# A change to a kernel

A Trainium2 kernel in raw Bass. Each change is traced through the code before it is run; then its result is given, and at the end why.

## The inputs

From the reference program:

~~~python
D_MODEL = 1024
BATCH = 1
SEQ = 512
DEPTH = 1
MLA_HEADS = 8
MLA_NOPE = 64
MLA_ROPE = 32
MLA_QK = MLA_NOPE + MLA_ROPE
MLA_V = 64
MLA_W = MLA_HEADS * MLA_V
MLA_Q_RANK = 256
MLA_KV_RANK = 128
ROPE_THETA = 10000.0
Q_BLOCK = 128
RWKV_HEADS = 8
RWKV_N = 64
RWKV_W = RWKV_HEADS * RWKV_N
DECAY_LORA = 64
AAA_LORA = 64
GATE_LORA = 128
MIX_W = MLA_W + RWKV_W
MLA_IN = MLA_Q_RANK + MLA_KV_RANK + MLA_ROPE
RWKV_IN = 3 * RWKV_W + DECAY_LORA + AAA_LORA + GATE_LORA
IN_W = MLA_IN + RWKV_IN
N_GROUPS = 4
EXPERTS_PER_GROUP = 8
N_EXPERTS = N_GROUPS * EXPERTS_PER_GROUP
TOP_K = 2
D_EXPERT = 256
NORM_EPS = 1e-6
LNX_EPS = 64e-5
DEPTH_2 = 2
DA_HEADS = 4
DA_QK_DIM = 64
DA_V_DIM = 2 * DA_QK_DIM
RET_HEADS = 4
RET_QK_DIM = 64
RET_V_DIM = 64
RET_CHUNK = 128
SC_WIDTH = 256
SC_GROUPS = 4
CONV_W = 3
D_FF = 2816
REL_BUCKETS = 32
REL_MAX_DIST = 128
EPS = 1e-6
N_BRANCH = 3
DA_QK_W = DA_HEADS * 2 * DA_QK_DIM
DA_V_W = DA_HEADS * DA_V_DIM
RET_QK_W = RET_HEADS * RET_QK_DIM
def setup_inputs(seed=0):
    out = dict(first_inputs(seed))
    for name, value in second_inputs(seed + 1).items():
        if name != "x":
            out[name + "_2"] = value
    return out
def setup_inputs(seed=0):
    import zlib
    import numpy as np
    out = dict(_drawn_inputs(seed))
    spreads = {}
    factors = {'g_cq': 2.941,
     'rw_w2': 2.778,
     'rw_k_k': 4.054,
     'rw_k_a': 4.206,
     'rw_lnx_g': 3.236,
     'rw_lnx_b': 3.528,
     'b_group': 4.934,
     'b_expert': 3.555,
     'b_gate_2': 8.0,
     'da_q_norm_g_2': 8.0,
     'da_k_norm_g_2': 8.0,
     'da_lambda_2': 3.966,
     'da_subln_g_2': 5.196,
     'ret_norm_g_2': 7.346,
     'sc_conv_b_2': 8.0,
     'ffn_conv_b_2': 8.0}
    for name, (base, spread) in spreads.items():
        noise = np.random.default_rng([zlib.crc32(name.encode()), seed]).standard_normal(out[name].shape)
        drawn = base * np.exp(spread * noise) if base else spread * noise
        out[name] = __import__('jax').numpy.asarray(drawn.astype(out[name].dtype))
    for name, factor in factors.items():
        out[name] = (out[name] * factor).astype(out[name].dtype)
    return out
~~~

## The kernel

This version passes the check below. Parts that the changes do not touch are left out, as marked.

~~~python
from contextlib import ExitStack
import numpy as np
import concourse.bass as bass
from concourse import mybir
F32 = mybir.dt.float32
F32R = mybir.dt.float32r
I32 = mybir.dt.int32
ALU = mybir.AluOpType
ACT = mybir.ActivationFunctionType
AX = mybir.AxisListType
P = 128
T = 512
NT = T // P
D = 1024
KD = D // P
# ... lines 16 to 19 left out
QR, KVR = 256, 128
HR, RN = 8, 64
RW = HR * RN
# ... lines 23 to 38 left out
R = 6
ARENA = 55 * 512 + 4
TPS = 8
CONST_COLS = [("ident", 128), ("ones", 128), ("blk64", 128), ("perm64", 128),
# ... lines 43 to 53 left out
def offsets(cols):
    at, out = 0, {}
    for name, n in cols:
# ... lines 57 to 61 left out
HALVES = [f"{x}{c}" for x in ("rgt", "scb", "scc", "scx") for c in range(2)]
WIN_BESIDE_HEADS = 6
# ... lines 64 to 69 stand in the diff
PRODUCTS = {"abT": ("AT", "BT"), "ab": ("BT", "AT"), "ak": ("KT", "AT"), "br": ("BT", "RT"), "kr": ("KT", "RT")}
def rwkv_prepare(c):
# ... lines 72 to 100 left out
def job_names():
# ... lines 102 to 137 left out
    for n in range(len(dunits)):
# ... lines 139 to 143 left out
        l += AMID.get(n, [])
# ... lines 145 to 153 left out
    return {"A": a, "M": m, "B": [f"cb{m_}_{NPAIR - 1}" for m_ in range(8)], "L": l, "F": f}
def build(nc, ts_, out):
# ... lines 156 to 162 stand in the diff
        base[s] = list(at)
        at = [x + times * u for x, u in zip(at, uses[s])]
    base["F"] = [0] * 8
    last_user = {"A": [f"win{m}" for m in range(18)] + [f"wo{m}" for m in range(8)],
                 "M": ["gu0"] * 8 + ["md1_0"] * 4,
                 "F": ["fg0", "fu0", "fg1", "fu1", "fd7", "fd7"],
                 "L": [f"dav{NT - 1}"] * 4 + [f"rv{NT - 1}"] * 2
# ... lines 170 to 176 left out
    n_slots = {s: len(v) for s, v in last_user.items()}
# ... lines 178 to 183 left out
    C, nC = offsets(CONST_COLS)
# ... lines 185 to 188 left out
    with ExitStack() as ctx:
        def sb(name, shape, dt=F32):
            return ctx.enter_context(nc.sbuf_tensor(name, shape, dt))
        def sem(name):
            return ctx.enter_context(nc.semaphore(name))
        X = sb("X", [P, KD, T])
        with nc.sbuf_tensor("H", [P, KD, T], F32) as H:
            pass
        H_high = sb("H_high", [P, KD, T], F32R)
        with nc.sbuf_tensor("ring", [P, R, TPS * P], F32) as ring:
            pass
        ring_low = sb("ring_low", [P, R, TPS * P], F32R)
        with nc.sbuf_tensor("early", [P, nCE + nA1 + nW1], F32) as early:
            pass
        H_low = sb("H_low", [P, KD, T], F32R)
        W_high = sb("W_high", [P, 2, TPS * P], F32R)
# ... lines 205 to 211 stand in the diff
        with nc.sbuf_tensor("arena", [P, ARENA], F32) as arena:
            pass
        arena_split = sb("arena_split", [P, ARENA], F32R)
        bank = [ctx.enter_context(nc.psum_tensor(f"bank{b}", [P, 512], F32)) for b in range(8)]
# ... lines 216 to 219 left out
        bank_full = [sem(f"bank_full{b}") for b in range(8)]
        bank_free = [sem(f"bank_free{b}") for b in range(8)]
        slot_full = [sem(f"slot_full{r}") for r in range(R)]
# ... lines 223 to 230 stand in the diff
        posts = {}
        ended = []
        def ev(name):
            if name not in events:
                events[name] = sem(name)
            return events[name]
        def cc(name, p=slice(0, P), n=None):
            o, w = C[name] if name in C else CE[name]
            return (cst if name in C else early)[p, o:o + (n or w)]
        def par(t, tab, name, i=0, n=1, p=slice(0, P)):
# ... lines 241 to 244 left out
        class Engine:
            def __init__(self, eng, name):
                self.e, self.name = eng, name
                self.sec, self.l = "A", 0
                self.chain, self.n = (sem(f"{name}_chain"), 0) if name in ("dve", "act", "pool") else (None, 0)
# ... lines 250 to 259 stand in the diff
            def taken(self, job):
                b, n = self.use(job)
                return FREE[JOB[job][0]][b], n + 1 + (JOB[job][0] == "F")
            def emptied(self, job):
# ... lines 264 to 278 stand in the diff
            def chained(self):
                self.n += 1
                return self.chain
            def restart(self):
                self.e.wait_ge(self.chain, self.n)
# ... lines 284 to 290 stand in the diff
        def ts(o, a, s1, s2, op0, op1=None):
            return V.tensor_scalar(o, a, s1, s2, op0, op1) if op1 is not None else V.tensor_scalar(o, a, s1, None, op0)
        def stt(o, a, s, b, op0, op1):
            return V.scalar_tensor_tensor(out=o, in0=a, scalar=s, in1=b, op0=op0, op1=op1)
        def act_(o, i, f, bias=0.0, scale=1.0, accum=None):
            if f == ACT.Copy:
                return S.activation(o, i, f)
            kw = {} if accum is None else {"accum_out": accum}
            if isinstance(bias, float) and bias != 0.0:
                bias = small[0:o.shape[0], BIAS[bias]:BIAS[bias] + 1]
            return S.activation(o, i, f, bias=bias, scale=scale, **kw)
# ... lines 302 to 305 left out
        def log_of(sc, o, ps, eps, scale=1.0):
# ... lines 307 to 310 left out
        def tiles4(ap):
            return ap.rearrange("p (n w) -> p n w", n=4)
# ... lines 313 to 318 stand in the diff
        Q1, K1 = ch(m0 + 3072, 8), ch(m0 + 3072 + 4096, 8)
        o_ = m0 + 3072 + 8192
        VT1, PT1, S1, TM = ch(o_, 4), ch(o_ + 2048, 4), ch(o_ + 4096, 2), ch(o_ + 5120, 6)
# ... lines 322 to 327 stand in the diff
        names = ["LW", "A", "KK", "KP", "B", "SQ", "RS", "L", "EL", "ENL", "ELX", "YS", "GL", "GS", "GR"]
        names += [f"{n}{q}" for q in range(2) for n in ("RT", "TKV", "TKB", "TKK", "TI", "MB", "MR", "KV", "RD", "BON", "G")]
        W = {n: arena[:, m0 + 512 * i:m0 + 512 * (i + 1)] for i, n in enumerate(names)}
        for i, n in enumerate(("ST", "US")):
            W[n] = arena[:, m0 + 512 * len(names) + 128 * i:m0 + 512 * len(names) + 128 * i + 128]
        for q in range(2):
            W[f"DC{q}"] = arena[:, 27968 + 8 * q:27976 + 8 * q]
        W.update(YB=W["LW"], MT=W["LW"], TT=W["A"], TKA=W["KK"], KH=W["KK"], KT=W["KP"], BT=W["B"], XX=W["SQ"], MK=W["RS"],
                 BH=W["ENL"], AT=W["ELX"])
        halves_ = [slice(0, 64), slice(64, 128)]
        def blk(hh, i_):
            return slice(256 * hh + 64 * i_, 256 * hh + 64 * i_ + 64)
# ... lines 340 to 345 left out
        def weights(pe, s, sec="A", it=0):
            g = slot0[sec] + s
            r = g % R
            n = g // R + 1
            if sec != "A":
                n = n + pe.l * (n_slots[sec] // R)
            pe.e.wait_ge(slot_full[r], 16 * n)
            return ring[:, r, :].rearrange("p (k n) -> p k n", k=TPS)
        mm = nc.tensor.matmul
        SPARE_OUT, SPARE_HALF = arena[:, 26944:27968], arena[:, 26432:26944]
        def out_weights(pe, m, half=False):
# ... lines 357 to 360 left out
            pe.e.wait_ge(slot_full[s % R], 16 * (s // R + 1))
            return (SPARE_OUT if m == 6 else ring[:, s % R, :]).rearrange("p (k n) -> p k n", k=TPS)
        def latent_half(pe, m, ks):
            w = out_weights(pe, m, True)
            if ks[0] == 0:
# ... lines 366 to 368 left out
            for k in ks:
                i = mm(bank_of(f"wp{m}")[:, :], w[:, k, :], H[:, k, :], start=k == 0, stop=k == 3)
            if ks[-1] == 3:
                i.then_inc(pe.fills(f"wp{m}"), 1)
        def pe_A(pe):
# ... lines 374 to 393 stand in the diff
            mm(bank_of("ssq1")[:, :], cc("ones"), Q1[:, 0, :], start=True, stop=True).then_inc(pe.fills("ssq1"), 1)
            for m in range(1, 4):
                project(m)
            ps = bank_of("cqss")
            for c in range(2):
                pe.e.wait_ge(*pe.nth("cqsq", c + 1))
                i = mm(ps[:, :], cc("ones"), TM[:, c, :], start=c == 0, stop=c == 1)
            i.then_inc(pe.fills("cqss"), 1)
            ps = bank_of("ckvss")
            pe.e.wait_ge(*pe.nth("cqsq", 3))
            mm(ps[:, :], cc("ones"), TM[:, 2, :], start=True, stop=True).then_inc(pe.fills("ckvss"), 1)
# ... lines 405 to 409 left out
            for i_ in range(NT):
                pe.e.wait_ge(*pe.emptied(f"vm{i_}"))
                ps = bank_of(f"vm{i_}")
                mm(ps[:, :], CQ[:, 2, i_ * P:(i_ + 1) * P], uv, start=True, stop=True).then_inc(pe.fills(f"vm{i_}"), 1)
            pe.e.wait_ge(*pe.emptied("krp"))
            pe.e.wait_ge(*pe.nth("kev", 1))
            mm(bank_of("krp")[0:QK, :], cc("perm96", slice(0, QK), QK), KG[0:QK, :], start=True, stop=True).then_inc(pe.fills("krp"), 1)
            for h in range(HM):
# ... lines 418 to 424 left out
                mm(ps[0:NOPE, :], par(w1, W1, "uk", h * NOPE, NOPE), CQ[:, 2, :], start=True, stop=True).then_inc(pe.fills(f"k{h}"), 1)
                if h < WIN_BESIDE_HEADS:
                    project(6 + h, range(0, 4))
                for j, x in enumerate("qk"):
# ... lines 429 to 432 left out
                    mm(ps[0:QK, :], cc("ones", slice(0, QK), QK), TM[0:QK, j, :], start=True, stop=True).then_inc(pe.fills(f"{x}ss{h}"), 1)
# ... lines 434 to 447 left out
            def turn(n):
# ... lines 449 to 513 left out
            for i_ in range(NT):
                for x in range(2):
# ... lines 516 to 520 left out
                    for c in range(4):
                        i = nc.tensor.transpose(ps[:, c * P:(c + 1) * P], H[:, 4 * x + c, i_ * P:(i_ + 1) * P], ident)
                    i.then_inc(pe.fills(job), 1)
            pe.e.wait_ge(*pe.emptied("ssq2"))
# ... lines 525 to 531 stand in the diff
                for j in range(min(i_ + 1, NT)):
                    i = mm(ps[:, i_ * NE:(i_ + 1) * NE], BEFORE if j == i_ else cc("ones"), mask[:, j, :],
# ... lines 534 to 697 left out
        def act_A(sc):
            e = sc.e
            for c in range(KD):
                if c % 4 == 0:
                    e.wait_ge(ev(f"x_in{c // 4}"), 16 if c else 32)
                act_(Q1[:, c, :], X[:, c, :], ACT.Square).then_inc(sc.tells("sq1"), 1)
            log_exp_tables()
            sc.e.wait_ge(*sc.filled("ssq1"))
            ps = bank_of("ssq1")
            sc.e.wait_ge(*sc.nth("columns", 3))
# ... lines 708 to 714 stand in the diff
                sc.e.wait_ge(*sc.nth("angles", n + 1))
                act_(o[0:QK, 0, :], o[0:QK, 0, :], ACT.Sin).then_inc(sc.tells("sines"), 1)
            log_exp_tables()
            def feature_out(m):
                sc.e.wait_ge(*sc.filled(f"win{m}"))
                ps = bank_of(f"win{m}")
                act_(RAW[:, {4: 12, 5: 13}.get(m, m - 6), 1:513], ps[:, :], ACT.Copy).then_inc(sc.takes(f"win{m}"), 1)
            for j, (x, n, k) in enumerate((("cqss", QR, 3), ("ckvss", KVR, 4))):
                sc.e.wait_ge(*sc.filled(x))
                ps = bank_of(x)
# ... lines 725 to 732 stand in the diff
                act_(VT1[:, i_, :], ps[:, :], ACT.Copy).then_inc(sc.takes(f"vm{i_}"), 1)
            for h in range(HM):
                for j, x in enumerate("qk"):
# ... lines 736 to 739 left out
                    act_(TM[0:w, j, :], (Q1 if x == "q" else K1)[0:w, h, :], ACT.Square).then_inc(sc.tells("qksq"), 1)
                for j, x in enumerate("qk"):
# ... lines 742 to 744 left out
                        sc.e.wait_ge(*sc.nth("qkn", 3 * h - 2 + 2 * j))
                    log_of(sc, TM[0:QK, 2 + j, :], ps[0:QK, :], EPS, 1.0 / QK)
# ... lines 747 to 753 stand in the diff
                s = SU[n % 4][:, 0:w]
                act_(s, s, ACT.Exp, bias=unit_col("neg", n), accum=unit_col("sum", n)).then_inc(sc.tells("mexp"), 1)
# ... lines 756 to 762 stand in the diff
                sc.e.wait_ge(*sc.taken(f"mo{c}"))
                act_(TM[:, c, :], OM[c], ACT.Square).then_inc(sc.tells("mosq"), 1)
            sc.e.wait_ge(*sc.filled("moss"))
            ps = bank_of("moss")
            log_of(sc, TM[:, 4, :], ps[:, :], EPS, 1.0 / 512)
            sc.e.wait_ge(sc.chain, sc.n)
            inverse_root(TM[:, 4, :]).then_inc(sc.takes("moss"), 1)
# ... lines 770 to 774 left out
            def scaled(c):
                act_(H[:, c, :], X[:, c, :], ACT.Identity, scale=par(p1, A1, "g_ffn", c)).then_inc(sc.tells("h2"), 1)
            for c in range(KD):
                sc.e.wait_ge(*sc.taken(f"wo{c}"))
                act_(SQ2[:, c, :] if c else R2, X[:, c, :], ACT.Square).then_inc(sc.tells("sq2"), 1)
# ... lines 780 to 797 left out
            act_(FIRST_ROWS[:, 512:1024], bank_of("px1")[:, :], ACT.Copy).then_inc(sc.takes("px1"), 1)
# ... lines 799 to 815 left out
        def rwkv_act(sc, part, c, n):
# ... lines 817 to 848 left out
            elif part == "keyed":
                sc.e.wait_ge(*sc.filled(f"rwk{c}"))
                act_(W[f"KV{q}"], bank_of(f"rwk{c}")[:, :], ACT.Copy).then_inc(sc.takes(f"rwk{c}"), 1)
            elif part == "read":
                rd = W[f"RD{q}"].rearrange("p (n x w) -> p n x w", n=NT, x=2)
                for pp in range(2):
                    sc.e.wait_ge(*sc.filled(f"rta{c}_{pp}"))
                    act_(rd[:, :, pp, :], bank_of(f"rta{c}_{pp}")[:, 0:256].rearrange("p (n w) -> p n w", n=NT), ACT.Copy).then_inc(sc.takes(f"rta{c}_{pp}"), 1)
            elif part == "state":
# ... lines 858 to 860 left out
                act_(W["YS"][:, tk(n)], bank_of(f"cy{c}_{n}")[:, 0:64], ACT.Copy).then_inc(sc.takes(f"cy{c}_{n}"), 1)
            elif part == "mean":
                sc.e.wait_ge(*sc.taken(f"gm{c}"))
                act_(W["GS"], W["GL"], ACT.Square).then_inc(sc.tells("gnsq"), 1)
# ... lines 865 to 871 left out
        def dve_A(dv):
# ... lines 873 to 876 left out
            for c in range(KD):
                if c % 4 == 0:
                    e.wait_ge(ev(f"x_in{c // 4}"), 16 if c else 32)
                ts(K1[:, c, :], X[:, c, :], par(p1, A1, "g_mix", c), None, ALU.mult).then_inc(dv.tells("h1"), 1)
            for c in range(1, KD):
# ... lines 882 to 884 left out
                tt(Q1[:, 0, :], Q1[:, 0, :], Q1[:, c, :], ALU.add).then_inc(dv.chained() if c < KD - 1 else dv.tells("h1"), 1)
            def latent_out(m):
                dv.e.wait_ge(*dv.filled(f"win{m}"))
                dv.e.wait_ge(*dv.taken("ssq1"))
# ... lines 889 to 895 stand in the diff
            pos = PT1[0:QK, 0, :].bitcast(I32)
            ang, kf, r = PT1[0:QK, 1, :], PT1[0:QK, 2, :], PT1[0:QK, 3, :]
            V.tensor_copy(ang, pos).then_inc(dv.chained(), 1); dv.e.wait_ge(dv.chain, dv.n)
            ts(ang, ang, cc("inv_freq", slice(0, QK)), None, ALU.mult).then_inc(dv.chained(), 1); dv.e.wait_ge(dv.chain, dv.n)
# ... lines 900 to 911 left out
            dv.e.wait_ge(*dv.filled("win3"))
            tt(KR[64:96, 0, :], bank_of("win3")[64:96, :], TM[64:96, 5, :], ALU.mult).then_inc(dv.takes("win3"), 1)
            dv.e.wait_ge(*dv.taken("win3"))
            V.memset(KG[0:64, :], 0.0).then_inc(dv.chained(), 1); dv.e.wait_ge(dv.chain, dv.n)
            ts(KG[64:96, :], KR[64:96, 0, :], par(p1, A1, "g_kn", p=slice(64, 96)), None, ALU.mult).then_inc(dv.tells("kev"), 1)
            for x, ks, t, g in (("cqss", (0, 1), 3, "g_cq"), ("ckvss", (2,), 4, "g_ckv")):
                dv.e.wait_ge(*dv.taken(x))
                for k in ks:
                    stt(CQ[:, k, :], CQ[:, k, :], par(p1, A1, g, k if k < 2 else 0), TM[:, t, :], ALU.mult, ALU.mult).then_inc(dv.tells("cqn"), 1)
            tt(TM[64:96, 1, :], KR[64:96, 0, :], KR[64:96, 0, :], ALU.mult).then_inc(dv.tells("kev"), 1)
# ... lines 922 to 925 left out
            dv.e.wait_ge(*dv.taken("krp"))
            tt(KROT, KROT, PT1[64:96, 3, :], ALU.add).then_inc(dv.chained(), 1); dv.e.wait_ge(dv.chain, dv.n)
# ... lines 928 to 933 stand in the diff
                V.tensor_copy(K1[0:NOPE, h, :], ps[0:NOPE, :]).then_inc(dv.takes(f"k{h}"), 1)
                dst = Q1[0:QK, h, :]
                dv.e.wait_ge(*dv.taken(f"qss{h}"))
                dv.e.wait_ge(*dv.taken(f"q{h}"))
                stt(dst, dst, par(p1, A1, "g_qn", p=slice(0, QK)), TM[0:QK, 2, :], ALU.mult, ALU.mult).then_inc(dv.tells("qkn"), 1)
                dv.e.wait_ge(*dv.taken(f"kss{h}"))
                dv.e.wait_ge(*dv.taken(f"k{h}"))
                stt(K1[0:NOPE, h, :], K1[0:NOPE, h, :], par(p1, A1, "g_kn", p=slice(0, NOPE)), TM[0:NOPE, 3, :], ALU.mult, ALU.mult).then_inc(dv.tells("qkn"), 1)
                tt(K1[NOPE:QK, h, :], KROT, TM[64:96, 3, :], ALU.mult).then_inc(dv.tells("qkn"), 1)
                dv.e.wait_ge(*dv.filled(f"qp{h}"))
                tt(TM[0:QK, 4, :], bank_of(f"qp{h}")[0:QK, :], SIN[0:QK, 0, :], ALU.mult).then_inc(dv.takes(f"qp{h}"), 1)
# ... lines 945 to 947 left out
                tt(dst, dst, TM[0:QK, 4, :], ALU.add).then_inc(dv.tells("qkrot"), 1)
            for n in range(len(units1)):
# ... lines 950 to 952 left out
                if n % 2 and SHIFT_ORDER[n // 2] is not None:
                    c = SHIFT_ORDER[n // 2]
                    dv.e.wait_ge(*dv.taken(f"win{ {12: 4, 13: 5}.get(c, c + 6)}"))
                    tt(TM[:, c % 2, :], RAW[:, c, 0:512], RAW[:, c, 1:513], ALU.subtract).then_inc(dv.chained(), 1); dv.e.wait_ge(dv.chain, dv.n)
                    stt(RAW[:, c, 1:513], TM[:, c % 2, :], par(p1, A1, "mu", c), RAW[:, c, 1:513], ALU.mult, ALU.add).then_inc(dv.tells("shifted"), 1)
# ... lines 958 to 961 left out
            for c in range(4):
                stt(H[:, c, :], OM[c], par(p1, A1, "g_mla_out", c), TM[:, 4, :], ALU.mult, ALU.mult).then_inc(dv.tells("mla_out"), 1)
# ... lines 964 to 1029 left out
                V.tensor_tensor_scan(w["L"], cc("scan_keep"), w["LW"], 0.0, ALU.mult, ALU.add).then_inc(dv.tells("scan"), 1)
# ... lines 1031 to 1142 left out
        PLACED = [H_low[:, 4 + j, :] for j in range(2)]
        ROW_WEIGHT, ROW_INDEX = small[:, 16:16 + NPAIR], small[:, 32:32 + NPAIR]
        BEFORE = arena[:, rt0 - P:rt0]
# ... lines 1146 to 1313 left out
        def act_M(sc):
# ... lines 1315 to 1317 left out
            for p in range(NPAIR):
# ... lines 1319 to 1332 left out
                for n in range(2):
                    sc.e.wait_ge(*sc.filled(f"md{n}_{p}"))
                    act_(Y_HIGH[:, n, :], bank_of(f"md{n}_{p}")[:, :], ACT.Copy).then_inc(sc.tells("y_high"), 1)
        def dve_M(dv):
            dv.sec = "M"
            dv.restart()
            for p in range(NPAIR):
# ... lines 1340 to 1353 left out
                row, placed = ROW_INDEX[:, p:p + 1], PLACED[p % 2]
                ts(placed, ROW_OF[0], row, None, ALU.is_equal).then_inc(dv.chained(), 1); dv.e.wait_ge(dv.chain, dv.n)
                stt(placed, ROW_OF[1], row, placed.bitcast(F32), ALU.is_equal, ALU.add).then_inc(dv.tells("placed"), 1)
# ... lines 1357 to 1364 left out
                for n in range(2):
                    dv.e.wait_ge(*dv.nth("y_high", 2 * p + n + 1))
                    dv.e.wait_ge(*dv.filled(f"md{n}_{p}"))
                    tt(Y_LOW[:, n, :], bank_of(f"md{n}_{p}")[:, :], Y_HIGH[:, n, :].bitcast(F32), ALU.subtract).then_inc(dv.takes(f"md{n}_{p}"), 1)
        def combined(dv, p):
            for m in range(8):
                dv.e.wait_ge(*dv.filled(f"cb{m}_{p}"))
# ... lines 1372 to 1377 stand in the diff
            po.e.wait_ge(*po.nth("weights", 1))
            for n in range(2 * NT):
                rows = RT("to_row")[:, n:n + 1].bitcast(I32)
                nc.gpsimd.indirect_dma_start(sorted_w, bass.IndirectOffsetOnAxis(ap=rows, axis=0), RT("weight")[:, n:n + 1], None).then_inc(ev("weights_sorted"), 16)
            po.e.wait_ge(*po.nth("to_row", 1))
            for i_ in range(NT):
                po.e.wait_ge(*po.taken(f"ht{i_}_1"))
                po.e.wait_ge(*po.taken(f"ht{i_}_0"))
# ... lines 1386 to 1388 left out
        def pool_L(po):
            po.sec = "L"
            def split_low(s):
                slot = (slot0["L"] + s) % R
                if s - 1 in VECTOR_SLOTS:
                    po.e.wait_ge(*po.nth("w_split", s))
                po.e.wait_ge(*po.nth("w_high", s + 1))
                return G.tensor_tensor(ring_low[:, slot, :], ring[:, slot, :], W_high[:, s % 2, :].bitcast(F32), ALU.subtract)
            split_low(0).then_inc(ev("w_split"), 1)
            for l in range(L2):
                po.l = l
                for s in range(1, n_slots["L"] + (l < L2 - 1)):
                    if s not in VECTOR_SLOTS:
                        split_low(s).then_inc(po.tells("w_split"), 1)
                    if 0 <= s - HALF_SLOT - 2 < len(HALVES):
                        job = HALVES[s - HALF_SLOT - 2]
                        c = int(job[3])
                        half = {"rgt": RG[:, c, :], "scb": SCB[:, c, :], "scc": TL[:, 3 + c, :], "scx": SCX[:, c, 2:514]}[job[0:3]]
                        if job == HALVES[0]:
                            po.e.wait_ge(*po.taken("ssq3"))
                        po.e.wait_ge(*po.taken(job))
                        G.tensor_tensor(half, half, ROOT[:, :], ALU.mult).then_inc(po.tells("Lscaled"), 1)
# ... lines 1411 to 1452 left out
        def act_F(sc):
            with sc.e.Fori(0, NE) as l:
                sc.l = l
                for k in range(2):
                    sc.e.wait_ge(*sc.filled(f"fg{k}"))
# ... lines 1458 to 1464 stand in the diff
                tt(H[:, c, :], H[:, c, :], R2, ALU.mult).then_inc(dv.tells("f_rows"), 1)
# ... lines 1466 to 1484 left out
        def sp_F(sp):
# ... lines 1486 to 1490 left out
            for s in range(RF):
                e.dma_start(FRING[:, s, :, :], stream[at0["M"] + s].rearrange("p (k n) -> p k n", k=TPS)).then_inc(dense_slot_full[s], 16)
            e.dma_start(CBF[:, 0, :], scratch[0:1, :].to_broadcast([P, T])).then_inc(ev("comb_row"), 16)
            with e.Fori(0, NE - 1) as l:
                sp.l = l
                for s in range(RF):
                    sp.e.wait_ge(*sp.filled(last_user["F"][s]))
# ... lines 1498 to 1501 left out
                    e.dma_start(FRING[:, s, :, :], src.rearrange("p (k n) -> p k n", k=TPS)).then_inc(dense_slot_full[s], 16)
        c_ = lambda i, n=1: ch(512 * i, n)
        QL, KL, DAV, RQL, RKL, RV, RG, SCB = c_(0, 4), c_(4, 4), c_(8, 4), c_(12, 2), c_(14, 2), c_(16, 2), c_(18, 2), c_(20, 2)
        RVt = arena[:, 512 * 16:512 * 18].rearrange("p (n w) -> p n w", n=NT)
        BIASB = c_(22, 4)
        SCX = arena[:, 512 * 26:512 * 26 + 1032].rearrange("p (n w) -> p n w", n=2)
# ... lines 1508 to 1518 left out
        TL = c_(49, 6)
# ... lines 1520 to 1566 left out
        def pe_L(pe):
            pe.sec = "L"
            e = pe.e
            for l in range(L2):
# ... lines 1571 to 1585 left out
                for x, w_, per in (("dav", 512, 2), ("rv", 256, 4)):
# ... lines 1587 to 1589 left out
                    for k in range(KD):
                        if k % per == 0:
                            wh, wl = split_weights(per)
# ... lines 1593 to 1614 left out
                def chunk(job, first=False):
                    wh, wl = split_weights(TPS)
# ... lines 1617 to 1646 left out
                def turn(n):
# ... lines 1648 to 1666 left out
                for n, (h, i_) in enumerate(dunits):
# ... lines 1668 to 1676 left out
                    if n % 2 == 0:
                        wh, wl = split_weights(TPS)
# ... lines 1679 to 1725 left out
                for m in range(8):
# ... lines 1727 to 1729 left out
                    wh, wl = split_weights(TPS)
# ... lines 1731 to 1736 left out
                for m in range(8):
                    wh, wl = split_weights(TPS)
# ... lines 1739 to 1748 left out
                for m in range(8):
                    pe.e.wait_ge(*pe.emptied(f"fo{m}"))
                    ps = bank_of(f"fo{m}")
                    for k in range(KF):
                        t_ = m * KF + k
                        if t_ % TPS == 0:
                            s = n_slots["L"] - KF + t_ // TPS
                            wh, wl = split_weights(TPS)
# ... lines 1757 to 1762 left out
                        if t_ % TPS == TPS - 1 and ends_inside(s):
                            i.then_inc(pe.tells("w_used"), 1)
                    i.then_inc(pe.fills(f"fo{m}"), 1)
        def act_L(sc):
            sc.sec = "L"
            e = sc.e
            sc.restart()
            e.wait_ge(slot_full[slot0["L"] % R], 16 * (slot0["L"] // R + 1))
            act_(W_high[:, 0, :], ring[:, slot0["L"] % R, :], ACT.Copy).then_inc(ev("w_high"), 1)
            sc.e.wait_ge(*sc.nth("x_ready", 1))
            e.wait_ge(ev("comb_stored"), 16)
            e.wait_ge(ev("g_next"), 16)
# ... lines 1775 to 1781 stand in the diff
                sc.e.wait_ge(*sc.nth("x_ready", 1))
                e.dma_start(p2[:, :], ts_["p2"][bass.ds(l, 1)].rearrange("a p n -> (a p) n")).then_inc(ev("p2_in"), 16)
                if l < L2 - 1:
                    sc.e.wait_ge(*sc.nth("Lh", KD))
                    e.dma_start(G_NEXT, ts_["p2"][l + 1][:, 0:KD]).then_inc(ev("g_next"), 16)
                next_slot, inside = iter(range(1 + (l > 0), n_slots["L"] + 2 * (l < L2 - 1))), iter(range(1, 25))
                def split_high(n):
                    for _ in range(n):
                        s = next(next_slot)
                        g = slot0["L"] + s
                        sc.e.wait_ge(slot_full[g % R], 16 * (g // R + 1 + l * (n_slots["L"] // R)))
                        if s == n_slots["L"] + 1:
                            sc.e.wait_ge(*sc.filled("fo7"))
                        elif s >= 2:
                            job = last_user["L"][s - 2]
                            if ends_inside(s - 2):
                                sc.e.wait_ge(*sc.nth("w_used", next(inside)))
                            else:
                                sc.e.wait_ge(*sc.filled(job))
                        act_(W_high[:, s % 2, :], ring[:, g % R, :], ACT.Copy).then_inc(sc.tells("w_high"), 1)
# ... lines 1802 to 1900 left out
                for c in range(KD):
# ... lines 1902 to 1904 left out
                    act_(H_high[:, c, :], X[:, c, :], ACT.Identity, scale=q2("g_ffn", c)).then_inc(sc.tells("Lhh"), 1)
                    act_(SQL[:, c, :], X[:, c, :], ACT.Square).then_inc(sc.tells("Lsq"), 1)
# ... lines 1907 to 1923 left out
                else:
                    split = 2
                    e.wait_ge(ev("g_next"), 32 + l * 16)
                    for m in range(8):
# ... lines 1928 to 1931 left out
                        act_(H_high[:, m, :], X[:, m, :], ACT.Identity, scale=G_NEXT[:, m:m + 1]).then_inc(sc.tells("Lhh"), 1)
                        act_(square_of(m), X[:, m, :], ACT.Square).then_inc(sc.tells("Lsq"), 1)
# ... lines 1934 to 1937 left out
        def turned_L(sc, n):
# ... lines 1939 to 1941 left out
            if i_ == 0 and h >= 2:
                sc.e.wait_ge(*sc.filled(f"do{h - 2}"))
# ... lines 1944 to 1956 stand in the diff
                    sq = tt(ACC, ACC, square_of(c), ALU.add)
                    if c < KD - 1:
# ... lines 1959 to 1962 left out
            for l in range(L2):
# ... lines 1964 to 1968 left out
                dv.e.wait_ge(*dv.nth("Lh", KD))
# ... lines 1970 to 2145 left out
                for k in range(KF):
# ... lines 2147 to 2166 left out
                    tt(low, t, high.bitcast(F32), ALU.subtract).then_inc(dv.tells("Lhid"), 1)
                for m in range(8):
# ... lines 2169 to 2176 left out
                    dv.e.wait_ge(*dv.nth("Lhh", 2 * KD + m + 1))
                    stt(H_low[:, m, :], X[:, m, :], G_NEXT[:, m:m + 1], H_high[:, m, :].bitcast(F32), ALU.mult, ALU.subtract).then_inc(dv.tells("Lh"), 1)
# ... lines 2179 to 2183 left out
                        else:
                            sq.then_inc(dv.tells("Lsum"), 1)
# ... lines 2186 to 2192 stand in the diff
            for x in range(2):
                e.dma_start(X[:, 4 * x:4 * x + 4, :], ts_["x"][:, 4 * x:4 * x + 4, :]).then_inc(ev(f"x_in{x}"), 16)
            def fill(s, sec, at_=None):
                r = (slot0[sec] + s) % R
                src = stream[at0[sec] + s] if at_ is None else \
                    stream[bass.ds(at_ + (at0[sec] + s), 1)].rearrange("a p n -> (a p) n")
                e.dma_start(ring[:, r, :], src).then_inc(slot_full[r], 16)
# ... lines 2200 to 2207 left out
            def expert_slots(at_, s, n):
# ... lines 2209 to 2211 left out
                return stream[bass.ds(at_ * RM + (at0["M"] + s), n)].rearrange("a p n -> p a n")
            CLEARED_AT, CLEARED_ROWS = (11, 13, 15, 17), ROWS // 4
            n_in = n_slots["A"] - 8
            for s in range(n_in + R):
                if s >= R:
                    sp.e.wait_ge(*sp.filled(last_user["A"][s - R]))
                fill(s, "A")
                if s == 0:
                    e.dma_start(cst[:, 0:MATRICES], ts_["consts"][:, 0:MATRICES]).then_inc(ev("matrices_in"), 16)
                if s == 1:
# ... lines 2222 to 2229 stand in the diff
                        e.dma_start(sorted_w.rearrange("(n w) a -> n (w a)", w=D), ts_["zero_row"].to_broadcast([(ROWS + 2 * T) // D, D])).then_inc(ev("rows_cleared"), 16)
                    e.dma_start(sorted_x[part:part + CLEARED_ROWS, :], ts_["zero_row"].to_broadcast([CLEARED_ROWS, D])).then_inc(ev("rows_cleared"), 16)
            sp.e.wait_ge(*sp.nth("mla_out", 4))
            e.wait_ge(slot_full[0], 16 * 4)
# ... lines 2234 to 2240 stand in the diff
            fill_down(0)
            fill_gates(1, 1)
            sp.e.wait_ge(*sp.filled("wo5"))
            e.dma_start(ring[:, 4:6, :], expert_slots(1, 4, 2)).then_inc(ev("ring_down"), 16)
            sp.e.wait_ge(*sp.filled("wo7"))
            e.dma_start(ring[:, 0:4, :], expert_slots(2, 0, 4)).then_inc(ev("ring_gates"), 16)
# ... lines 2247 to 2252 left out
            sp.sec = "M"
            for p in range(NPAIR - 1):
# ... lines 2255 to 2260 left out
                    e.dma_start(XG[1 - j], sorted_x[(p + 3) * P:(p + 4) * P, :]).then_inc(ev(f"rows_in{1 - j}"), 16)
                sp.e.wait_ge(*sp.filled(f"md1_{p}"))
# ... lines 2263 to 2268 stand in the diff
            nl = n_slots["L"]
            for l in range(L2 - 1):
                sp.l = l
                for s in range(R, nl):
                    sp.e.wait_ge(*sp.filled(last_user["L"][s - R]))
                    fill(s, "L", l * nl)
                for s in range(R):
                    sp.e.wait_ge(*sp.filled(last_user["L"][nl - R + s]))
                    fill(s, "L", (l + 1) * nl)
            sp.l = L2 - 1
            for s in range(R, nl):
                sp.e.wait_ge(*sp.filled(last_user["L"][s - R]))
# ... lines 2281 to 2299 left out
        def _(eng):
            sc = Engine(eng, "act")
            eng.dma_start(arena[0:QK, o_ + 2048:o_ + 2048 + 512].bitcast(I32), ts_["positions"].to_broadcast([QK, T])).then_inc(ev("pos_in"), 16)
# ... lines 2303 to 2305 left out
            dense(sc, act_F)
            act_L(sc)
# ... lines 2308 to 2313 stand in the diff
        def _(eng):
            dv = Engine(eng, "dve")
# ... lines 2316 to 2320 left out
            dve_L(dv)
        assert sorted(set(ended)) == sorted((j, x) for j in JOB for x in ("free", "full")), \
# ... lines 2323 to 2328 stand in the diff
def shape_constants(cols):
# ... lines 2330 to 2380 left out
def kernel(**a):
# ... lines 2382 to 2384 left out
    def cols(v):
# ... lines 2386 to 2402 left out
    win = np.concatenate([w[:, 0:QR + KVR], kr, feat[:, 3 * RW:3 * RW + P], feat[:, 3 * RW + P:], feat[:, 0:3 * RW]], 1)
# ... lines 2404 to 2410 left out
        dq, dk, dv, rq, rk, rv, rg, sb_, sc_, sx, gt = (w[:, o[i]:o[i + 1]] for i in range(11))
# ... lines 2412 to 2469 left out
~~~

## The check

Each version is built for the chip and then run in the instruction-level simulator with its race detector on. The run must end, and the outputs must be finite and agree with the reference within bounds. A version can fail by a data race, a semaphore race, a deadlock, NaN or inf, wrong values, a read of memory that it has not written, or a refusal by the build. The simulator fills memory that was never written with NaN and refuses most reads of bytes that still belong to an earlier tile.

## Change 1, to the kernel above

~~~diff
--- before.py
+++ after.py
@@ -64,6 +64,7 @@
 WIN_BESIDE_UNITS = {5 * j + i: (12 + j, ks) for j in range(6) for i, ks in enumerate((range(0, 3), range(3, 6), range(6, 8)))}
 SHIFT_ORDER = [0, 1, 2, 3, 4, 5, 12, 13, 6, 7, 8, 9, None, 10, None, 11]
 AHEAD = 2
+BANKS = {"A": 8, "M": 8, "B": 8, "L": 8, "F": 4}
 def ends_pair(unit):
     return unit[0] % 2 == 1 and unit[1] == NT - 1
 LEVELS = (2, 4, 8, 16, 32)
@@ -156,7 +157,7 @@
     jobs = job_names()
     JOB = {name: (sec, n) for sec, names in jobs.items() for n, name in enumerate(names)}
     assert len(JOB) == sum(map(len, jobs.values()))
-    uses = {s: [len(range(b, len(jobs[s]), 8)) for b in range(8)] for s in jobs}
+    uses = {s: [len(range(b, len(jobs[s]), BANKS[s])) for b in range(BANKS[s])] for s in jobs}
     base, at = {}, [0] * 8
     TIMES = {"A": 1, "M": 1, "B": 1, "L": L2}
     for s, times in TIMES.items():
@@ -205,7 +206,9 @@
         assert nCE + nA1 + nW1 == KD * T + 2 * TPS * P
         p1 = early[:, nCE:nCE + nA1]
         w1 = early[:, nCE + nA1:nCE + nA1 + nW1]
-        cst = sb("cst", [P, nC])
+        with nc.sbuf_tensor("cst", [P, nC], F32) as cst:
+            pass
+        cst_split = sb("cst_split", [P, nC], F32R)
         p2 = sb("p2", [P, nA2])
         small = sb("small", [P, 64])
         ROOT = sb("root", [P, T])
@@ -223,8 +226,8 @@
         gates_full = [[sem(f"gates_full{j}_{x}") for x in range(2)] for j in range(2)]
         down_full = [sem(f"down_full{x}") for x in range(2)]
         dense_slot_full = [sem(f"dense_slot_full{r}") for r in range(RF)]
-        dense_bank_full = [sem(f"dense_bank_full{b}") for b in range(8)]
-        dense_bank_free = [sem(f"dense_bank_free{b}") for b in range(8)]
+        dense_bank_full = [sem(f"dense_bank_full{b}") for b in range(BANKS["F"])]
+        dense_bank_free = [sem(f"dense_bank_free{b}") for b in range(BANKS["F"])]
         FULL = {x: dense_bank_full if x == "F" else bank_full for x in jobs}
         FREE = {x: dense_bank_free if x == "F" else bank_free for x in jobs}
         events = {}
@@ -250,10 +253,10 @@
             def use(self, job):
                 s, n = JOB[job]
                 assert s == self.sec or self.sec != "A", (job, self.sec)
-                b = n % 8
+                turn, b = divmod(n, BANKS[s])
                 if s == self.sec:
-                    return b, base[s][b] + n // 8 + self.l * uses[s][b]
-                return b, base[s][b] + n // 8 + (TIMES[s] - 1) * uses[s][b]
+                    return b, base[s][b] + turn + self.l * uses[s][b]
+                return b, base[s][b] + turn + (TIMES[s] - 1) * uses[s][b]
             def filled(self, job):
                 b, n = self.use(job)
                 return FULL[JOB[job][0]][b], n + 1
@@ -264,15 +267,16 @@
                 b, n = self.use(job)
                 return FREE[JOB[job][0]][b], n + (JOB[job][0] == "F")
             def nth(self, name, n=1):
+                n += IN_FIRST_STAGE.get(name, 0) if self.sec == "L" else 0
                 return ev(name), n + self.l * PER[name] if name in PER else n
             def landed(self, name):
                 return ev(name), 16 + self.l * 16
             def fills(self, job):
                 ended.append((job, "full"))
-                return FULL[JOB[job][0]][JOB[job][1] % 8]
+                return FULL[JOB[job][0]][JOB[job][1] % BANKS[JOB[job][0]]]
             def takes(self, job):
                 ended.append((job, "free"))
-                return FREE[JOB[job][0]][JOB[job][1] % 8]
+                return FREE[JOB[job][0]][JOB[job][1] % BANKS[JOB[job][0]]]
             def tells(self, name):
                 posts[name] = posts.get(name, 0) + 1
                 return ev(name)
@@ -284,7 +288,7 @@
                 self.e.sem_clear(self.chain)
                 self.n = 0
         def bank_of(job):
-            return bank[JOB[job][1] % 8]
+            return bank[JOB[job][1] % BANKS[JOB[job][0]]]
         V, S, G = nc.vector, nc.scalar, nc.gpsimd
         def tt(o, a, b, op):
             return V.tensor_tensor(o, a, b, op)
@@ -313,6 +317,7 @@
         def over4(ap):
             return ap.unsqueeze(1).to_broadcast([ap.shape[0], 4, 128])
         RS_ = 516
+        MATRICES = C["ret_decay"][0]
         RAW = arena[:, 0:14 * RS_].rearrange("p (n w) -> p n w", n=14)
         m0 = 14 * RS_ + 8
         CQ, KR, COS, SIN = ch(m0, 3), ch(m0 + 1536), ch(m0 + 2048), ch(m0 + 2560)
@@ -322,6 +327,10 @@
         SU = [S1[:, 0, :], S1[:, 1, :], COS[:, 0, :], SIN[:, 0, :]]
         OM = [Q1[:, 2 * p, :] for p in range(4)]
         KG, KROT = PT1[:, 1, :], PT1[64:96, 2, :]
+        SPLIT_HIGH = arena_split[:, 26688:27712].rearrange("p (j n) -> p j n", j=2)
+        SPLIT_LOW = [cst_split[:, MATRICES + 512 * k:MATRICES + 512 * k + 512] for k in range(6)]
+        SPLIT_LOW += [arena_split[:, 11 * RS_ + 1:11 * RS_ + 513], arena_split[:, o_ + 5120 + 5 * 512:o_ + 5120 + 6 * 512]]
+        FIRST_SPLIT, HALF = 4, 4
         def unit_col(kind, n):
             at_ = 16 + 4 * ("max", "neg", "sum", "inv").index(kind) + n % 4
             return small[:, at_:at_ + 1]
@@ -374,20 +383,37 @@
             e = pe.e
             def project(m, ks=range(KD)):
                 if ks[0] == 0:
-                    weights(pe, m)
+                    if m < FIRST_SPLIT:
+                        weights(pe, m)
                     if m >= 5:
                         pe.e.wait_ge(*pe.emptied(f"win{m}"))
-                w = ring[:, m % R, :].rearrange("p (k n) -> p k n", k=TPS)
                 ps = bank_of(f"win{m}")
-                o = ps[64:96, :] if m == 3 else ps[:, :]
-                for k in ks:
-                    if m == 0:
-                        pe.e.wait_ge(*pe.nth("h1", k + 1))
-                    if m == 4:
-                        pe.e.wait_ge(*pe.nth("h1", KD + 1 + k + 1))
-                    i = mm(o, w[:, k, 0:32] if m == 3 else w[:, k, :], K1[:, k, :] if m < 4 else H[:, k, :], start=k == 0, stop=k == KD - 1)
+                if m >= FIRST_SPLIT:
+                    i = project_split(m, ks, ps)
+                else:
+                    w = ring[:, m % R, :].rearrange("p (k n) -> p k n", k=TPS)
+                    o = ps[64:96, :] if m == 3 else ps[:, :]
+                    for k in ks:
+                        if m == 0:
+                            pe.e.wait_ge(*pe.nth("h1", k + 1))
+                        i = mm(o, w[:, k, 0:32] if m == 3 else w[:, k, :], K1[:, k, :], start=k == 0, stop=k == KD - 1)
                 if ks[-1] == KD - 1:
                     i.then_inc(pe.fills(f"win{m}"), 1)
+            def project_split(m, ks, ps):
+                wl = ring_low[:, m % R, :].rearrange("p (k n) -> p k n", k=TPS)
+                for k in ks:
+                    half = 2 * (m - FIRST_SPLIT) + k // HALF
+                    wh = SPLIT_HIGH[:, half % 2, :].rearrange("p (k n) -> p k n", k=HALF)[:, k % HALF, :]
+                    if k % HALF == 0:
+                        pe.e.wait_ge(*pe.nth("w_split", half + 1))
+                    if m == FIRST_SPLIT:
+                        pe.e.wait_ge(*pe.nth("Lh", k + 1))
+                    mm(ps[:, :], wh, H_high[:, k, :], start=k == 0, stop=False)
+                    mm(ps[:, :], wh, SPLIT_LOW[k], start=False, stop=False)
+                    i = mm(ps[:, :], wl[:, k, :], H_high[:, k, :], start=False, stop=k == KD - 1)
+                    if k == HALF - 1:
+                        i.then_inc(pe.tells("a_half"), 1)
+                return i
             project(0)
             e.wait_ge(ev("matrices_in"), 16)
             pe.e.wait_ge(*pe.nth("h1", KD + 1))
@@ -525,7 +551,7 @@
             mm(bank_of("ssq2")[:, :], cc("ones"), R2, start=True, stop=True).then_inc(pe.fills("ssq2"), 1)
             pe.e.wait_ge(*pe.emptied("pos"))
             ps = bank_of("pos")
-            e.wait_ge(ev("tables_in"), 32)
+            e.wait_ge(ev("before_in"), 16)
             pe.e.wait_ge(*pe.nth("mask", 1))
             mask = RT("mask").rearrange("p (n e) -> p n e", n=NT)
             for i_ in range(NT + 1):
@@ -708,7 +734,27 @@
             log_of(sc, TM[:, 5, :], ps[:, :], EPS, 1.0 / D)
             sc.e.wait_ge(sc.chain, sc.n)
             inverse_root(TM[:, 5, :]).then_inc(sc.takes("ssq1"), 1)
-            for m in range(3):
+            def split_rows(ks):
+                for k in ks:
+                    sc.e.wait_ge(*sc.nth("h1", KD + 1 + k + 1))
+                    act_(H_high[:, k, :], Q1[:, k, :], ACT.Copy).then_inc(sc.tells("Lhh"), 1)
+            def split_high(half):
+                m = FIRST_SPLIT + half // 2
+                if m >= n_in_slots:
+                    return
+                sc.e.wait_ge(slot_full[m % R], 16 * (m // R + 1))
+                if half >= 2:
+                    sc.e.wait_ge(*sc.filled(f"win{m - 1}")) if half % 2 else sc.e.wait_ge(*sc.nth("a_half", half // 2))
+                cols = slice(512 * (half % 2), 512 * (half % 2) + 512)
+                act_(SPLIT_HIGH[:, half % 2, :], ring[:, m % R, cols], ACT.Copy).then_inc(sc.tells("w_high"), 1)
+            n_in_slots = n_slots["A"] - 8
+            split_high(0)
+            split_high(1)
+            split_rows(range(0, 4))
+            sc.e.wait_ge(*sc.taken("win0"))
+            act_(TM[:, 0, :], CQ[:, 0, :], ACT.Square).then_inc(sc.tells("cqsq"), 1)
+            split_rows(range(4, KD))
+            for m in range(1, 3):
                 sc.e.wait_ge(*sc.taken(f"win{m}"))
                 act_(TM[:, m, :], CQ[:, m, :], ACT.Square).then_inc(sc.tells("cqsq"), 1)
             for n, o in enumerate((COS, SIN)):
@@ -725,8 +771,12 @@
                 log_of(sc, TM[:, k, :], ps[:, :], EPS, 1.0 / n)
                 sc.e.wait_ge(sc.chain, sc.n)
                 inverse_root(TM[:, k, :]).then_inc(sc.takes(x), 1)
+            split_high(2)
             feature_out(4)
+            split_high(3)
+            split_high(4)
             feature_out(5)
+            split_high(5)
             for i_ in range(NT):
                 sc.e.wait_ge(*sc.filled(f"vm{i_}"))
                 ps = bank_of(f"vm{i_}")
@@ -747,7 +797,9 @@
                     sc.e.wait_ge(sc.chain, sc.n)
                     inverse_root(TM[0:QK, 2 + j, :]).then_inc(sc.takes(f"{x}ss{h}"), 1)
                 if h < WIN_BESIDE_HEADS:
+                    split_high(2 * (h + 3))
                     feature_out(6 + h)
+                    split_high(2 * (h + 3) + 1)
             for n, (h, i_) in enumerate(units1):
                 sc.e.wait_ge(*sc.nth("mmax", n + 1))
                 w = (i_ + 1) * P
@@ -756,7 +808,10 @@
                 if n >= AHEAD:
                     mla_turned(sc, n - AHEAD)
                 if n in WIN_BESIDE_UNITS and WIN_BESIDE_UNITS[n][1][-1] == KD - 1:
-                    feature_out(WIN_BESIDE_UNITS[n][0])
+                    m = WIN_BESIDE_UNITS[n][0]
+                    split_high(2 * (m - FIRST_SPLIT + 1))
+                    feature_out(m)
+                    split_high(2 * (m - FIRST_SPLIT + 1) + 1)
             for n in range(len(units1) - AHEAD, len(units1)):
                 mla_turned(sc, n)
             for c in range(4):
@@ -889,7 +944,9 @@
                 tt(CQ[:, m, :], bank_of(f"win{m}")[:, :], TM[:, 5, :], ALU.mult).then_inc(dv.takes(f"win{m}"), 1)
             latent_out(0)
             for c in range(KD):
-                tt(H[:, c, :], K1[:, c, :], TM[:, 5, :], ALU.mult).then_inc(dv.tells("h1"), 1)
+                if c == 0:
+                    dv.e.wait_ge(*dv.filled("ssq1"))
+                tt(Q1[:, c, :], K1[:, c, :], TM[:, 5, :], ALU.mult).then_inc(dv.tells("h1"), 1)
             latent_out(1)
             e.wait_ge(ev("pos_in"), 16)
             e.wait_ge(ev("early_in"), 16)
@@ -928,6 +985,8 @@
             for h in range(HM):
                 dv.e.wait_ge(*dv.filled(f"q{h}"))
                 ps = bank_of(f"q{h}")
+                if h == 0:
+                    dv.e.wait_ge(*dv.nth("Lh", KD))
                 V.tensor_copy(Q1[0:QK, h, :], ps[0:QK, :]).then_inc(dv.takes(f"q{h}"), 1)
                 dv.e.wait_ge(*dv.filled(f"k{h}"))
                 ps = bank_of(f"k{h}")
@@ -1372,6 +1431,21 @@
                 if p:
                     dv.e.wait_ge(*dv.taken(f"cb{m}_{p - 1}"))
                 tt(X[:, m, :], X[:, m, :], bank_of(f"cb{m}_{p}")[:, :], ALU.add).then_inc(dv.takes(f"cb{m}_{p}"), 1)
+        def pool_A(po):
+            def split_low(half):
+                m, cols = FIRST_SPLIT + half // 2, slice(512 * (half % 2), 512 * (half % 2) + 512)
+                po.e.wait_ge(*po.nth("w_high", half + 1))
+                G.tensor_tensor(ring_low[:, m % R, cols], ring[:, m % R, cols], SPLIT_HIGH[:, half % 2, :].bitcast(F32), ALU.subtract).then_inc(po.tells("w_split"), 1)
+            split_low(0)
+            split_low(1)
+            for k in range(KD):
+                po.e.wait_ge(*po.nth("Lhh", k + 1))
+                if k == KD - 1:
+                    po.e.wait_ge(*po.taken("win3"))
+                row = arena_split[:, m0 + 3072 + 512 * k:m0 + 3584 + 512 * k].bitcast(F32)
+                G.tensor_tensor(SPLIT_LOW[k], row, H_high[:, k, :].bitcast(F32), ALU.subtract).then_inc(po.tells("Lh"), 1)
+            for half in range(2, 2 * (n_slots["A"] - 8 - FIRST_SPLIT)):
+                split_low(half)
         def pool_all(po):
             e = po.e
             e.wait_ge(ev("rows_cleared"), 5 * 16)
@@ -1458,7 +1532,7 @@
                     ps = bank_of(f"fg{k}")
                     act_(TGF[:, k, :], ps[:, :], ACT.Tanh, scale=0.5).then_inc(sc.tells("f_tanh"), 1)
         def dve_F(dv):
-            for b in range(8):
+            for b in range(BANKS["F"]):
                 V.memset(arena[:, 8704 + b:8705 + b], 0.0).then_inc(dense_bank_free[b], 1)
             dv.e.wait_ge(*dv.taken("ssq2"))
             for c in range(KD):
@@ -1775,7 +1849,7 @@
             for c in range(KD):
                 act_(H_high[:, c, :], X[:, c, :], ACT.Identity, scale=G_NEXT[:, c:c + 1]).then_inc(ev("Lhh"), 1)
                 if c >= 3:
-                    e.wait_ge(ev("Lh"), c)
+                    e.wait_ge(*sc.nth("Lh", c))
                 act_(square_of(c), X[:, c, :], ACT.Square).then_inc(ev("Lsq"), 1)
             for l in range(L2):
                 sc.l = l
@@ -1944,13 +2018,13 @@
             act_(PTL[h % 2][:, 0:i_ + 1, i_ * P:(i_ + 1) * P],
                          ps[:, 0:(i_ + 1) * P].rearrange("p (n w) -> p n w", n=i_ + 1), ACT.Copy).then_inc(sc.takes(f"dt{h}_{i_}"), 1)
         def dve_L(dv):
-            dv.e.wait_ge(ev("tables_in"), 32)
+            dv.e.wait_ge(ev("tables_in"), 16)
             dv.sec = "L"
             e = dv.e
             dv.restart()
             st = lambda ins: (ins.then_inc(dv.chained(), 1), dv.e.wait_ge(dv.chain, dv.n))
             for c in range(KD):
-                e.wait_ge(ev("Lhh"), c + 1)
+                e.wait_ge(*dv.nth("Lhh", c + 1))
                 stt(H_low[:, c, :], X[:, c, :], G_NEXT[:, c:c + 1], H_high[:, c, :].bitcast(F32), ALU.mult, ALU.subtract).then_inc(ev("Lh"), 1)
                 e.wait_ge(ev("Lsq"), c + 1)
                 if c:
@@ -2186,7 +2260,6 @@
                 dv.restart()
             dv.l = 0
         stream = ts_["stream"]
-        MATRICES = C["ret_decay"][0]
         def sp_all(sp):
             e = sp.e
             e.dma_start(p1, ts_["p1"][:, nCE:nCE + nA1]).then_inc(ev("x_in0"), 16)
@@ -2222,8 +2295,6 @@
                     e.dma_start(early[:, 0:nCE], ts_["p1"][:, 0:nCE]).then_inc(ev("early_in"), 16)
                 if s == 3:
                     e.dma_start(w1, ts_["w1"]).then_inc(ev("w1_in"), 16)
-                if s == 5:
-                    e.dma_start(cst[:, MATRICES:nC], ts_["consts"][:, MATRICES:nC]).then_inc(ev("tables_in"), 16)
                 if s in CLEARED_AT:
                     part = CLEARED_AT.index(s) * CLEARED_ROWS
                     if part == 0:
@@ -2234,7 +2305,7 @@
             e.dma_start(SPARE_OUT, stream[at0["A"] + 24]).then_inc(slot_full[0], 16)
             e.dma_start(SPARE_HALF, stream[at0["A"] + 25][:, 0:512]).then_inc(ev("half_in"), 16)
             sp.e.wait_ge(*sp.nth("rw_out", 4))
-            e.dma_start(BEFORE, ts_["before"]).then_inc(ev("tables_in"), 16)
+            e.dma_start(BEFORE, ts_["before"]).then_inc(ev("before_in"), 16)
             fill_gates(0, 0)
             sp.e.wait_ge(*sp.filled("wo1"))
             fill(25, "A")
@@ -2263,6 +2334,7 @@
                 fill_down(p + 1)
             for s in range(R):
                 fill(s, "L")
+            e.dma_start(cst[:, MATRICES:nC], ts_["consts"][:, MATRICES:nC]).then_inc(ev("tables_in"), 16)
             sp.sec, sp.l = "B", 0
             dense(sp, sp_F)
             sp.sec = "L"
@@ -2308,6 +2380,7 @@
         @block.gpsimd
         def _(eng):
             po = Engine(eng, "pool")
+            pool_A(po)
             pool_all(po)
             pool_L(po)
         @block.vector
@@ -2323,6 +2396,7 @@
             (set((j, x) for j in JOB for x in ("free", "full")) ^ set(ended), len(ended))
         for n, per in PER.items():
             assert posts.get(n, 0) in (per, L2 * per) or n in ("x_ready", "w_high", "w_split", "Lsq", "Lhh", "Lsum", "Lh"), (n, posts.get(n), per)
+IN_FIRST_STAGE = {"w_high": 28, "w_split": 28, "Lhh": 8, "Lh": 8}
 PER = {"w_used": 24, "w_high": 132, "w_split": 132, "Lbr": 8, "Lhid": 22, "f_tanh": 2, "f_comb": 2, "x_ready": 1, "Lsq": 16, "Lhh": 16, "Lsum": 2, "Lscaled": 8, "Lgt": 24, "Lh": 16, "Lqsq": 8, "Lqkn": 8, "Lrot": 4, "Lrgt": 2, "Llam": 1,
        "Llexp": 1, "Lrsq": 2, "Lmax": 32, "Lexp": 32, "Lprob": 16, "Losq": 4, "Ly": 8,
        "Lfc": 22, "Lconv": 22, "Lft": 22, "Lgpad": 1, "Lbgate": 1}
~~~

### Trace

1. Hunks in order.
- `BANKS` gives section F four banks. `uses`, `use`, `fills`, `takes`, `bank_of` and the dense semaphore lists follow it.
- `cst` becomes an alias pair with `cst_split` (F32R).
- `nth` adds `IN_FIRST_STAGE` in section L.
- `MATRICES` moves up. `SPLIT_HIGH`, `SPLIT_LOW`, `FIRST_SPLIT` and `HALF` are new.
- `project` for m >= 4 becomes `project_split`, three F32R products, with new semaphore `a_half`.
- The position matmuls wait on `before_in` 16.
- act_A gains `split_rows` and `split_high`.
- dve_A writes h to Q1 and waits for `ssq1` and for `Lh` 8.
- `pool_A` is new.
- dve_F presets four banks.
- Waits at the start of section L go through `nth`, and `tables_in` drops to 16.
- The table DMA moves to after the L fills.

2. Addresses. RS_ = 516, so m0 = 7232 and Q1 starts at 10304. o_ = 7232+3072+8192 = 18496, and TM is 23616..26688. `SPLIT_HIGH` is 26688..27712, starting where TM ends. The rwkv names are 37*512 = 18944 columns, ending at 26176; ST and US end at 26432; DC starts at 27968. SPARE_HALF (26432..26944) and SPARE_OUT (26944..27968) overlap. Their DMAs follow `sp.nth("mla_out", 4)`. ScalarE passes `feature_out(17)` before the `moss` chain that mla_out needs, so all readers are done.

3. Do the SPLIT_LOW rows collide? Row 6 is 11*516+1 = 5677..6189, which is RAW[:, 11, 1:513]. `feature_out(17)` writes it after `filled("win17")`, when the last matmul has read it. Row 7 is 23616+2560 = TM[:, 5]. Pool waits `taken("win3")` before k = 7, and win3 is the last printed reader of the inverse norm. Printed head code uses TM 0 to 4; lines 945-947 are left out. Rows 0..5 lie in cst from MATRICES, 3072 columns; whether nC reaches that far is in left-out lines.

4. Q1. Squares are summed into Q1[:, 0], which PE reads for ssq1. DVE overwrites it after `filled("ssq1")`, and `latent_out(0)` already waits for `taken("ssq1")`. h1 counts: 8 rows, 1 sum, then 8, so `nth("h1", KD + 1 + k + 1)` is 10 for k = 0 and 17 for k = 7. Pool's `row` at m0+3072+512k is Q1[:, k]. Head 0's copy into Q1 waits for Lh 8, which implies Pool and, through Lhh, ScalarE have read every row.

5. Split weights, first trip. `split_high(0)`: m = 4, `slot_full[4]` >= 16, columns 0..512, w_high 1. Pool writes ring_low slot 4, columns 0..512, w_split 1. PE at k = 0 waits for w_split 1 and Lh 1. At k = 4 half is 1 and it waits for w_split 2. The ring wait dropped from PE is carried DMA, ScalarE, Pool, PE. HALF*128 = 512 agrees with the views.

6. Can SPLIT_HIGH be overwritten too early? Half 2 (m = 5) waits for a_half 1, posted at k = 3 of win4. PE had waited for w_split 1, so Pool's read is done as well. Half 3 waits for `filled("win4")`. Middle, half 18 (m = 13): a_half 9, which is win12's first half, posted in `range(3, 6)`. `slot_full[1]` >= 48 needs fill 13, which needs win7. Last: half 27 belongs to win17; half 28 gives m = 18 = 26-8 and returns. Pool stops at 2*(18-4) = 28. Refills of a ring slot wait for the win job that consumed Pool's low part, so that reuse is ordered too.

7. Is there a cycle? ScalarE does halves 0 and 1, rows 0..3, the win0 square, then rows 4..7, asking DVE only for win0 and h rows, both issued early. Pool's k = 7 needs win3 taken, which needs PE's project(3), ahead of the cq norms. Half 2 stands before `feature_out(4)` and needs only win4's first half. Half 3 follows it and feeds win5's second half. Head h makes half 2(h+3) before `feature_out(6 + h)` and the odd one after, so PE in head h+1 has both. Units continue: n = 2 makes halves 18 and 19, used from n = 5. DVE's Lh wait in head 0 depends, of DVE's own work, only on earlier work. No cycle appears in the printed lines.

8. Pool previously started at `rows_cleared`; pool_A goes first and asks only for stage-one events. Its operands are all SBUF, and subtract on GpSimd into F32R is the operation pool_L already uses. H_high aliases H; H is next written by mla_out, after win17.

9. Shared counters. Halves: 28 for w_high and w_split; rows: 8 for Lhh and Lh. These equal `IN_FIRST_STAGE`. In L, Pool's first wait is w_high 29, ScalarE waits for Lh c+8, and DVE for Lhh 9 onwards. `nth` also adds `self.l * PER`. Is l zero in the prologue? act_L already uses `sc.nth("x_ready", 1)` there, which needs l = 0 after act_F; the reset for DVE is in the left-out `dense`. DVE's first Lh increment follows Lhh 9, well after Pool's eight. The PER assertion exempts all four names.

10. Tables. cst from MATRICES is now loaded after the pair loop. SP's waits on md jobs put it after every matmul reading SPLIT_LOW. DVE waits for 16 before any L work; PE and ScalarE in L need DVE's Lh, so they inherit it. Does anything before L read those columns? Printed uses are ones, ident, perm96, inv_freq and scan_keep. The old PE wait of 32 counted BEFORE together with the tables, and BEFORE now has its own 16. Whether left-out routing code reads a table there is not shown.

11. F banks. If F has the twelve jobs fg, fu and fd0..7, each bank serves three per expert. Each free semaphore gets one preset, from `range(BANKS["F"])`, and `use` multiplies l by `uses`. F is not in TIMES, so the `zip` with a four-long list never runs. Bank reuse within an expert, fd0 after fg0, is held by `emptied`. The PE loop is left out; draining each job in list order would be safe.

12. PSUM group: start at k = 0 on the first product, stop on the third product at k = 7, no second start in between. Dropped is only low times low, so accuracy stays near fp32.

13. Weighing. No printed line yields a fault. The riskiest new access is ScalarE's rewrite of SPLIT_HIGH, closed by the a_half and `filled(f"win{m - 1}")` waits. Residual risk lies in hidden readers of the late tables, TM[:, 5], and the F loop's order. The forecast is a pass.

Verdict before the run: it passes the check (chance of passing: 76 in 100).

### Result

The version read memory that it had not written, or went out of bounds.

~~~text
RuntimeError: Attempt to read data for sbuf tensor arena_split (id: 20) accessed memory that's potentially conflicting with
  - arena (line 215, 
~~~

## Trying a fix

The message names a read through `arena_split` of bytes that conflict with `arena`; line 215 is where `arena` is allocated in the failing version, and the rest is cut. Both names cover the same memory. DVE writes h with `tt(Q1[:, c, :], ...)`, and `Q1` comes from `ch(m0 + 3072, 8)`, likely a view of `arena`. In `pool_A`, `row` starts at m0 + 3072 + 512k = 10304 + 512k, exactly `Q1[:, k, :]`, but is taken from `arena_split`, which never wrote those bytes. The semaphores order the read correctly; the name is wrong. The new `row` line sets it off. A repair must read through the writer's name. Changing DVE's write instead would turn h into F32R and lose its low part. The other printed split reads use the name that wrote them.

~~~diff
--- before.py
+++ after.py
@@ -1443,5 +1443,5 @@
                 if k == KD - 1:
                     po.e.wait_ge(*po.taken("win3"))
-                row = arena_split[:, m0 + 3072 + 512 * k:m0 + 3584 + 512 * k].bitcast(F32)
+                row = Q1[:, k, :]
                 G.tensor_tensor(SPLIT_LOW[k], row, H_high[:, k, :].bitcast(F32), ALU.subtract).then_inc(po.tells("Lh"), 1)
             for half in range(2, 2 * (n_slots["A"] - 8 - FIRST_SPLIT)):
~~~

Pool now reads each h row through the view that DVE wrote, at the same address and in F32, as ScalarE already does. No count, wait or space changes. PE's reads of `SPLIT_HIGH` and of the last two `SPLIT_LOW` rows stay under `arena_split`, which writes them. The first fault may have hidden a left-out use of `TM[:, 5]`, a late table read or an order slip in section F, so some risk remains. Chance of passing: 77 in 100.

The patched version was refused by the build.

~~~text
DOES NOT COMPILE: (TensorTensor: I-15788)Source Kernel "kernel:"File "kernel.py",line 1446 [INTERNAL_ERROR] [NCC_IBIR228] State buffer allocation failed: total size of tensors that need to be allocated in state buffer to execute I-15788 exceeds state buffer per-partition capacity.
Total accessed bytes per partition: 241704
Tensor details:
arena: 112656 Bytes per Partition and total of: 14419968 Bytes in SB
H_high: 16384 Bytes per Partition and total of: 2097152 Bytes in SB
arena_split: 112656 Bytes per Partition and total of: 14419968 Bytes in SB
SB partition size: 229376
[cut]
~~~

### A second try, on top of the first

The run shows that the first try fell short: the refusal falls on the patched subtract before any simulation, so its diagnosis is neither confirmed nor refuted. The build counts every tensor name that one instruction uses. With `row` in `arena` and `SPLIT_LOW[6]` or `SPLIT_LOW[7]` in `arena_split`, 112656 + 112656 + 16384 = 241704 bytes exceed 229376, though the two big names share memory. Rows 0 to 5 go to `cst_split` and escape this. A repair must keep the writer's name on the read and never pair both names. Rows 6 and 7 can pass through `SPLIT_LOW[5]` before row 5 claims it, then be copied to `arena_split`. No other printed instruction of the change pairs the names. Pool's waits must order the reuse, and PE must await all eight rows before k = 5.

~~~diff
--- before.py
+++ after.py
@@ -408,5 +408,5 @@
                         pe.e.wait_ge(*pe.nth("w_split", half + 1))
                     if m == FIRST_SPLIT:
-                        pe.e.wait_ge(*pe.nth("Lh", k + 1))
+                        pe.e.wait_ge(*pe.nth("Lh", k + 1 if k < 5 else KD))
                     mm(ps[:, :], wh, H_high[:, k, :], start=k == 0, stop=False)
                     mm(ps[:, :], wh, SPLIT_LOW[k], start=False, stop=False)
@@ -1439,10 +1439,16 @@
             split_low(0)
             split_low(1)
-            for k in range(KD):
+            for n, k in enumerate((0, 1, 2, 3, 4, 6, 7, 5)):
                 po.e.wait_ge(*po.nth("Lhh", k + 1))
-                if k == KD - 1:
-                    po.e.wait_ge(*po.taken("win3"))
-                row = Q1[:, k, :]
-                G.tensor_tensor(SPLIT_LOW[k], row, H_high[:, k, :].bitcast(F32), ALU.subtract).then_inc(po.tells("Lh"), 1)
+                if n > 5:
+                    po.e.wait_ge(*po.nth("Lh", n))
+                i = G.tensor_tensor(SPLIT_LOW[min(k, 5)], Q1[:, k, :], H_high[:, k, :].bitcast(F32), ALU.subtract)
+                if k > 5:
+                    i.then_inc(po.chained(), 1)
+                    po.e.wait_ge(po.chain, po.n)
+                    if k == KD - 1:
+                        po.e.wait_ge(*po.taken("win3"))
+                    i = G.tensor_copy(SPLIT_LOW[k], SPLIT_LOW[5].bitcast(F32))
+                i.then_inc(po.tells("Lh"), 1)
             for half in range(2, 2 * (n_slots["A"] - 8 - FIRST_SPLIT)):
                 split_low(half)
~~~

Each subtract now pairs `arena` with `cst_split`, and each copy pairs `cst_split` with `arena_split`, so neither carries both large names. The chain orders each copy after its subtract, and the `Lh` waits order reuse of the staging row. `Lh` still ends at eight, and the win3 wait depends on nothing from Pool, so no cycle arises. The risks are Pool's chain count in left-out lines and faults hidden so far, such as a left-out use of `TM[:, 5]`. Chance of passing: 72 in 100.

The patched version passed the check.

The run confirms the read through `Q1` and that staging meets the build limit; nothing ran on a chip. The patch only quiets the check over names: the values stay the same. At win4, k = 5 now awaits all eight rows, and Pool makes two extra copies. "= 241704" is false as a sum: the three terms give 241696, and the message does not itemise the other 8 bytes of its total. "Never pair both names" is too strong: by the message's sizes both alone total 225312, below 229376.

## Why change 1 failed

The simulator keeps the writer by tensor name, so most reads through a second name over the same bytes, this one included, are refused, whatever the semaphores order. The first message names the two tensors, and the pass with the read moved to `Q1` bears the rule out. Before the change, DVE wrote the h rows as `H` and PE read them as `H`, so no name was crossed here.

The second message gives the build's rule: an instruction's tensors are added up by name, and aliases over one place count twice. For rows 6 and 7 the old `row` line kept within it by using one name for both source and destination; rows 0 to 5 go to `cst_split`.

The cure of the read satisfies the checker's bookkeeping. `arena_split` has the same shape and takes the place just released by `arena`, both views are 4-byte data, and h1 and Lhh order DVE, ScalarE and Pool. For this read a chip would therefore get the intended values (not run): only the checker objects to it.

The trace in hindsight. Step 4 went wrong: "Pool's `row` at m0+3072+512k is Q1[:, k]." The arithmetic is right, but equal addresses were taken as enough, and the name of the writer was not compared with the name of the reader. Step 8 passed over the same operand with "Its operands are all SBUF".

The printed code showed the pattern. `SPLIT_HIGH` is written and read as `arena_split`, `ring_low` is written and read as `ring_low`, and ScalarE in `split_rows` reads the rows as `Q1[:, k, :]`.

Step 13's "No printed line yields a fault." is false: the `row` line is printed in the diff and yields it. The step then named the rewrite of `SPLIT_HIGH` as the riskiest access, though its waits do close it. The doubts it left, over the late tables, `TM[:, 5]` and the order in section F, gave no fault: the patched version passed with four banks and both rows in place.

To carry over. Where a change adds a read of SBUF bytes that two tensor names cover, whether the second name is new or, as here, already there, list for that read the last write and the name it used; in this simulator a matching address and a correct semaphore do not make the read legal. When a repair changes a name, also add up the tensors that each instruction then uses, since the build counts aliases separately.
